# A change to a kernel

A Trainium2 kernel in raw Bass. Each change is traced through the code before it is run; then its result is given, and at the end why.

## The inputs

From the reference program:

~~~python
D_MODEL = 1024
BATCH = 1
SEQ = 512
DEPTH = 1
DEC_BATCH = 8
DEC_SEQ = 8
PAST_LEN = 2048
PAGE_SIZE = 128
HEAD_DIM = 64
D_ATTN = D_MODEL // 2
N_HEADS = D_ATTN // HEAD_DIM
N_KV_HEADS = N_HEADS // 4
GQA_GROUP = N_HEADS // N_KV_HEADS
KV_DIM = N_KV_HEADS * HEAD_DIM
N_BRANCH = 3
CMP_LEN = 32
CMP_STRIDE = 16
CMP_HIDDEN = HEAD_DIM
SEL_BLOCK = 64
N_SEL = 16
WINDOW = 512
ROT_DIM = HEAD_DIM // 4
ROPE_THETA = 500000.0
D_CONV = D_MODEL - D_ATTN
CONV_W = 3
D_MIX = D_ATTN + D_CONV
D_FF = ((8 * D_MODEL + 3 * 256 - 1) // (3 * 256)) * 256
N_IN = D_ATTN + 2 * N_BRANCH * KV_DIM + N_BRANCH * N_HEADS + 3 * D_CONV
Q_BLOCK = 64
EPS = 1e-6
NEG_INF = -1e30
SEL_BONUS = 1e3
kernel_name = 'hymba_nsa_shortconv_adaln_step'
~~~

The reference program's inputs, by name, type and shape:

~~~text
x_prompt: float32 [1, 512, 1024]
x_sample: float32 [8, 8, 1024]
cache_k_cmp: float32 [1, 160, 128, 2, 64]
cache_v_cmp: float32 [1, 160, 128, 2, 64]
cache_k_slc: float32 [1, 160, 128, 2, 64]
cache_v_slc: float32 [1, 160, 128, 2, 64]
state_k_win: float32 [1, 8, 512, 2, 64]
state_v_win: float32 [1, 8, 512, 2, 64]
state_conv: float32 [1, 8, 2, 512]
page_table: int32 [8, 16]
c_prompt: float32 [1, 1024]
c_sample: float32 [8, 1024]
w_ada: float32 [1, 1024, 6144]
b_ada: float32 [1, 6144]
ln1_g: float32 [1, 1024]
w_in: float32 [1, 1024, 2840]
q_norm_g: float32 [1, 64]
k_norm_g: float32 [1, 3, 64]
pe_cmp: float32 [1, 32, 64]
w_ck1: float32 [1, 2048, 64]
w_ck2: float32 [1, 64, 64]
w_cv1: float32 [1, 2048, 64]
w_cv2: float32 [1, 64, 64]
w_conv: float32 [1, 3, 512]
attn_out_g: float32 [1, 512]
conv_out_g: float32 [1, 512]
w_o: float32 [1, 1024, 1024]
ln2_g: float32 [1, 1024]
w_gu: float32 [1, 1024, 5632]
w_down: float32 [1, 2816, 1024]
~~~

## The kernel

This version passes the check below. Parts that the changes do not touch are left out, as marked.

~~~python
from contextlib import ExitStack
import concourse.bass as bass
import numpy as np
from concourse import mybir
ALU = mybir.AluOpType
ACT = mybir.ActivationFunctionType
AX = mybir.AxisListType.X
F32 = mybir.dt.float32
F32R = mybir.dt.float32r
I32 = mybir.dt.int32
U32 = mybir.dt.uint32
D = 1024
SEQ, NB, NQ = 512, 8, 8
TS = NB * NQ
TOK = SEQ + TS
HALF = TOK // 2
HD, NH, NKV, G = 64, 8, 2, 4
# ... lines 18 to 23 left out
NFT = NF // 128
NC1 = 30
NSEL_FREE = 13
LIFT, TIE = 2.0 ** 64, 1e-30
EPS = 1e-6
NEG = -1e30
QS = HD ** -0.5
WR = 4
CR = 4
TM = [128, 128, 128, 128, TS]
WIDE = TOK + TS
DN_ORDER = (4, 0, 1, 2, 3)
DN_KC = ((0, 1, 2, 3, 4, 5), (4, 3, 2, 1, 0, 5))
KEPT = NFT + 6
TQ, TKC, TVC, TKS, TVS, TKW, TVW, TG, TEND = 0, 512, 640, 768, 896, 1024, 1152, 1280, 1304
# ... lines 39 to 45 stand in the diff
HEADS_AT_ONCE = (4, 2, 1, 1)
STEPS = [(t, br, tuple(range(i, i + HEADS_AT_ONCE[t]))) for t in range(4) for br in range(2) for i in range(0, G, HEADS_AT_ONCE[t])]
NST = len(STEPS)
FIRST = [[s for s in range(NST) if STEPS[s][0] == t][0] for t in range(4)] + [NST]
# ... lines 50 to 60 stand in the diff
CONV_SCALE, SAMPLE_OUT, SAMPLE_SQUARE, ADA_ROWS, MOD_TURN, MOD_COLS, GATES, ROOT = 8, 9, 13, 14, 17, 18, 17, 22
def constants():
    c = np.zeros((128, C_END), np.float32)
    p = np.arange(128)
    c[:, C_ID:C_ID + 128] = np.eye(128)
    inv = np.float32(500000.0) ** (-np.arange(8, dtype=np.float32) * np.float32(2.0) / np.float32(16))
    def cs(pos):
        ang = pos.astype(np.float32)[:, None] * inv[None, :]
        return np.concatenate([np.cos(ang), np.sin(ang)], 1)
    for t in range(5):
        c[:, C_ROPE + 16 * t:C_ROPE + 16 * t + 16] = cs(t * 128 + p if t < 4 else PAST + p % NQ)
    c[:, C_ROPEC:C_ROPEC + 16] = cs(p * 16 + 31)
    c[:, C_CAUS + 384:C_CAUS + 512] = np.where(p[None, :] <= p[:, None], 0, NEG)
# ... lines 74 to 80 left out
    for gp in range(4):
# ... lines 82 to 92 left out
def plan_banks():
    start, ring, wide, low_ring, extra = [], [], [], [], []
# ... lines 95 to 111 left out
    for n in range(3):
        for m in range(4):
            ring += [("cv", n, m, h) for h in range(2)]
            if n == 2:
                if m < 2:
                    ring += [("xt", 16 + m, i) for i in range(4)]
                if m in (1, 2):
                    ring.append(("pre", 15 + m))
                if m == 0:
                    ring += [("qT", g) for g in range(4)] + [("kct", 0)]
                if m == 1:
                    ring.append(("cS", 0))
                if m in (2, 3):
                    ring.append(("cmp", 14 + m))
                if m == 2:
                    ring.append(("cPT", 0))
                if m == 3:
                    ring.append(("imp", 0))
    ring += [("kct", 1), ("ulast",), ("kTn",)]
    pairs = len(ring)
    def turned(gp, c):
        return [("T", gp, c, b) for b in range(2)]
    ring += turned(0, 0) + [("yss", 0)] + turned(0, 1) + [("yss", 1)]
    wide += [("cO", 0)]
    for gp in range(4):
        more = gp < 3
        ring += [("S", gp, 0)] + turned(gp, 2) + [("S", gp, 1)]
        ring += [("cS", gp + 1)] * more
        ring += turned(gp, 3) + [("S", gp, 2)] + turned(gp, 4) + [("kct", 2)] * (gp == 0) + [("S", gp, 3)]
        ring += [("cPT", gp + 1)] * more
        ring += [("S", gp, 4), ("Sn", gp)]
# ... lines 143 to 154 stand in the diff
            low_ring += [("pcPT", CMP_TURN[s], hh) for hh in range(2)]
        if s in Q_TURN:
            low_ring.append(("qP", Q_TURN[s]))
        if LAG <= s < NST + LAG:
            low_ring += [("pPT", s - LAG, k) for k in range(2)]
        if s in CMP_SCORE:
            low_ring += [("pcS", CMP_SCORE[s], k) for k in range(2)]
        if s in OUT_SUM:
            low_ring.append(("ss", OUT_SUM[s]))
        if s == MOD_TURN:
            low_ring.append(("mod", 1))
    wide += [("pO", t) for t in range(4)]
    extra += [("ada", 2), ("ada", 1)]
    before = len(ring)
    ring += [("wo", 0, 0), ("wo", 0, 1), ("oT", 4), ("ss", 3)]
    ring += [("wo", 0, t) for t in range(2, 5)]
    for t in range(6):
        if t < 5:
            ring.append(("wo", 1, t))
        if t == 5:
            ring += [("gu", 0, x, 0) for x in range(2)]
        if t:
            ring += [("hT", t - 1, h) for h in range(2)]
    for i, h in GU_ORDER[1:]:
        ring += [("gu", i, x, h) for x in range(2)]
    ring += [("dn", n, t) for n in range(2) for t in DN_ORDER]
    at, used = {}, [0] * 8
    for keys, banks in ((start, (0, 1, 2, 3, 4, 5, 7)), ([("ada", 0)], (6,)), ([("cmp", 15)], (7,)),
                        ([("in", n, t) for n in range(3) for t in range(5)], range(8)),
                        (ring[:pairs], (0, 1, 2, 3, 4, 5)), (ring[pairs:before], (0, 1, 2, 3, 4)),
                        (low_ring, (0, 1, 2, 3, 4)), (extra, (5,)),
                        (ring[before:], (0, 1, 2, 3, 4, 5)), (wide, (6, 7))):
        for i, k in enumerate(keys):
# ... lines 188 to 200 left out
def decoder_kernel(nc, a, o):
    at = plan_banks()
    chunks = plan_weights()
    chunk_of = {k: i for i, (k, _) in enumerate(chunks)}
    with ExitStack() as ctx:
        place = {}
        def sb(name, cols, dt=F32, parts=128):
            place[name] = -(-nc.sbuf_base // 32) * 32
            return ctx.enter_context(nc.sbuf_tensor(name, [parts, cols], dt))
# ... lines 210 to 217 left out
        cst = sb("cst", C_END)
        hbuf = sb("hbuf", 8 * TOK)
        hT = hbuf[:, :].rearrange("p (k n) -> p k n", k=8)
        kTc = hbuf[:, 0:2048].rearrange("p (b s n) -> p b s n", b=2, s=2)
        pT = hbuf[:, 2048:4096].rearrange("p (s n) -> p s n", s=16)
        pTn = hbuf[0:TS, 4096:4352].rearrange("p (x n) -> p x n", x=2)
        ppT = [hbuf[:, c:c + 512].rearrange("p (k n) -> p k n", k=4) for c in (0, 512, 3072, 3584)]
        ppTc = hbuf[0:PNC, 1024:2048].rearrange("p (h n) -> p h n", h=8)
        proj = sb("proj", 5 * TEND)
        pj = proj[:, :].rearrange("p (t n) -> p t n", t=5)
        xs = proj[:, 0:5 * D].rearrange("p (t n) -> p t n", t=5)
        wring = sb("wring", WR * 2048)
        wch = wring[:, :].rearrange("p (r k n) -> p r k n", r=WR, k=4)
        arena = sb("arena", NFT * TOK)
# ... lines 232 to 235 left out
        late = arena[:, CR * 2048:NFT * TOK]
        hcT = late[:, 0:4 * TOK].rearrange("p (f n) -> p f n", f=4)
        ssb, wsb = late[:, 0:2112], late[:, 2112:2688]
        pTw = late[:, 2688:3200].rearrange("p (s n) -> p s n", s=4)
        x1t = late[:, 2688:3712].rearrange("p (s n) -> p s n", s=2)
        osm = late[0:TS, 0:1536].rearrange("p (h c n) -> p h c n", h=8, c=3)
        otmp, sqo = late[:, 1536:2048], late[:, 2048:2560]
        ulr = pj[TS:TS + 18, 4, 0:512]
        uvT = sb("uvT", 4 * TOK)
# ... lines 245 to 249 left out
        crow, scrow = hbuf[0:9, 2 * D:3 * D], hbuf[0:9, D:2 * D]
        ptf = hbuf[0:NB, 0:128]
        sgb = uvT[:, 0:2 * TOK].rearrange("p (s n) -> p s n", s=2)
        yt = uvT[:, 2 * TOK:2 * TOK + 1024].rearrange("p (s n) -> p s n", s=2)
        mem = sb("mem", 4 * TOK + 2048 + 7168)
        vTt = mem[:, 0:4 * TOK]
        vT = vTt.rearrange("p (f n) -> p f n", f=4)
        att = mem[:, 4 * TOK + 2048:]
        w1v = att[:, 0:2048].rearrange("p (x j r h) -> p x j r h", x=2, j=8, r=2)
        gbc = att[:, 5120:7168].rearrange("p (s n) -> p s n", s=2)
        rk1, yrs = att[:, 2048:2948], att[:, 4864:5440]
        kTn = att[:, 3584:3712].rearrange("p (x n) -> p x n", x=2)
        kcT = [att[:, c:c + 128] for c in (4096, 4224, 4352, 4480, 4608, 4736, 3712, 3840, 3968)]
        kcm = att[:, 4864:6016].rearrange("p (b n) -> p b n", b=9)
        vcm = att[:, 6016:7168].rearrange("p (b n) -> p b n", b=9)
        nrm_room = [(att[:, 4096:4608], att[:, 4608:4864]), (uvT[:, 2088:2216], uvT[:, 2216:2280])]
        xcmp = [z.rearrange("p (j k c) -> p j k c", j=8, k=2) for z in
                (uvT[:, 0:2048], vTt[:, 0:2048], uvT[:, 0:512], uvT[:, 512:1024])]
        arows = sb("arows", 1536)
# ... lines 269 to 277 stand in the diff
        cT = sb("cT", 256)
        stT = sb("stT", 64)
        modt = sb("modt", 288)
        mod = modt[:, :].rearrange("p (l x k b) -> p l x k b", l=2, x=2, k=8)
        gains = sb("gains", 256)
        ulast = sb("ulast", 72)
        gat = sb("gat", 120)
        gate = gat[:, :].rearrange("p (t h c) -> p t h c", t=5, h=8)
# ... lines 286 to 292 stand in the diff
        half = slv[:, 0:2 * NC].rearrange("p (k n) -> p k n", k=2)
        slu = slv[:, 256:256 + 2 * NC].rearrange("p (k n) -> p k n", k=2)
        orows = uvT[:, 0:4 * 192]
        orow = orows[:, :].rearrange("p (g c n) -> p g c n", g=4, c=3)
        pti = sb("pti", 16, I32, parts=NB)[:, :]
        idx = sb("idx", 8, U32)
        idh = sb("idh", 16, U32)
        pebt = sb("pebt", 2, parts=64)
        pct = sb("pct", 8 * PNC)
        pcp = pct[:, :].rearrange("p (h n) -> p h n", h=8)
        epst = sb("epst", 1)
        ident = cst[:, C_ID:C_ID + 128]
        ws = pairs_at("ws", mem, 0, 8192)[:, :].rearrange("p (s x n) -> p s x n", s=2, x=2)
        hhi = pairs_at("hhi", hbuf, 0, 8 * TOK)[:, :].rearrange("p (k n) -> p k n", k=8)
        ws1 = [[pairs_at(f"ws1_{i}_{x}", z, c0, 2048)[:, :] for x, (z, c0) in enumerate(places)]
               for i, places in enumerate((((arena, 4096), (arena, 6144)), ((mem, 4 * TOK + 4096), (arena, 0))))]
        h1hi = [z[:, WIDE * k:WIDE * k + WIDE] for n, z in
                [(n, pairs_at(f"h1hi_{i}", z, c0, n * WIDE)) for i, (n, z, c0) in enumerate(
# ... lines 311 to 317 left out
        dn_hi = [pairs_at(f"dn_hi{i}", z, c0, 4 * WIDE)[:, :].rearrange("p (k n) -> p k n", k=4)
                 for i, (z, c0) in enumerate(((hbuf, 0), (cst, C_ROPE)))]
        dn_lo = [[(k0, n, pairs_at(f"dn_lo{i}_{k0}", z, c0, n * SEQ)[:, :].rearrange("p (k n) -> p k n", k=n))
                  for k0, n, z, c0 in places]
                 for i, places in enumerate((((0, 4, hbuf, 4 * WIDE),), ((0, 2, mem, 8192), (2, 2, proj, 5 * D))))]
        first_hi = [pairs_at(f"first_hi{k}", z, c0, WIDE)[:, :].rearrange("p (k n) -> p k n", k=1)
                    for k, (z, c0) in enumerate(((arows, 0), (uvT, 2 * TOK)))] + [dn_hi[0][:, k:k + 1] for k in (2, 3)]
        first_lo = [pairs_at(f"first_lo{k}", z, c0, SEQ)[:, :].rearrange("p (k n) -> p k n", k=1)
                    for k, (z, c0) in enumerate(((arows, WIDE), (selb, 0)))] + [dn_lo[0][0][2][:, k:k + 1] for k in (2, 3)]
        in_tail, dn_tail = selb[0:TS, :], sgb[0:TS, 0, 0:512]
        qP = [z[:, t] for z in [pairs_at(f"qP{i}", tile, c0, 2048)[:, :].rearrange("p (t y g n) -> p t y g n", t=2, y=2, g=4)
                                for i, (tile, c0) in enumerate(((mem, 4 * TOK + 2048), (arena, 0)))] for t in range(2)]
        kP = [pairs_at(f"kP{y}", tile, c0, 1024)[:, :].rearrange("p (x n) -> p x n", x=2)
              for y, (tile, c0) in enumerate(((mem, 4 * TOK + 2048 + 2560), (arena, 4096)))]
        kcP = pairs_at("kcP", sb("kcP_room", 64), 0, 64)[:, :].rearrange("p (y n) -> p y n", y=2)
# ... lines 333 to 347 left out
        (cleared, scrow_ready, x_square, x_root, xn_ready, hT_ready, u_end_ready, y_ready, y_square, y_inv,
# ... lines 349 to 352 left out
         h1_hi, halves_ready, first_high, first_low, ada_read, kp_high, kp_low, qp_high, in_tail_ready, dn_tail_ready) = (sem(n) for n in (
# ... lines 354 to 357 left out
            "h1_hi halves_ready first_high first_low ada_read kp_high kp_low qp_high in_tail_ready dn_tail_ready").split())
        def ps(key):
            return bank[at[key][0]]
        def want_free(eng, key):
            b, n = at[key]
            if n:
                eng.wait_ge(bank_free[b], n)
        def want_filled(eng, key):
            b, n = at[key]
            eng.wait_ge(bank_filled[b], n + 1)
        def want_emptied(eng, key):
            b, n = at[key]
            eng.wait_ge(bank_free[b], n + 1)
        def fills(ins, key):
            ins.then_inc(bank_filled[at[key][0]], 1)
# ... lines 373 to 393 left out
        def high(copy, dst, src):
            return copy(dst, src)
# ... lines 396 to 453 left out
        def probs(s, k, j):
            w = 128 * (STEPS[s][0] + 1)
            return psb[(2 * s + k) % 8][:, w * j:w * j + w]
        def column(s, k, j):
            return 8 * (s % 4) + k * len(STEPS[s][2]) + j
        block = ctx.enter_context(nc.Block())
        @block.sync
        def _(sp):
# ... lines 462 to 464 left out
            def load(i):
# ... lines 466 to 506 left out
                if kind == "wo" and kh == 0:
                    for k in range(NKV):
# ... lines 509 to 584 left out
            for b in range(NB):
                sp.dma_start(late[NQ * b:NQ * b + NQ, 0:1536].rearrange("q (h n) -> q h n", h=8),
# ... lines 587 to 592 left out
            for n in range(2):
                for i, t in enumerate(DN_ORDER):
# ... lines 595 to 600 left out
        def _(pool):
# ... lines 602 to 620 left out
            for i, (name, b, last) in enumerate(caches):
                if i >= CR:
                    want_filled(pool, caches[i - CR][2])
                if i == 2:
                    hidden_load(0)
                    hidden_load(1)
                    for x, w in enumerate(("w_ck2", "w_cv2")):
# ... lines 628 to 667 left out
            for s in range(NST):
                t, br, gs = STEPS[s]
                pool.wait_ge(p_recip, s + 1)
                for k in range(NKV):
                    for j, g in enumerate(gs):
                        c, h, z = column(s, k, j), G * k + g, probs(s, k, j)
                        pool.tensor_scalar(z, z, pinv[:, c:c + 1], gate[:, t, h, 1 + br:2 + br], ALU.mult, ALU.mult).then_inc(p_scaled, 1)
                if s == GATES:
                    want_filled(pool, ("pS", GATES, 0))
# ... lines 677 to 691 left out
        def spread_chunks(copy, u, i, n):
            key = ("xt", u, i)
            for k in range(2):
                ins = copy(xcmp[u % 2 + (0 if u < 16 else 2)][64 * (i % 2):64 * (i % 2) + 64, 4 * (i // 2):4 * (i // 2) + 4, k, 0:n],
# ... lines 696 to 698 left out
        def _(act):
# ... lines 700 to 706 left out
            for name, n in (("ln1_g", 8), ("ln2_g", 8), ("attn_out_g", 4), ("conv_out_g", 4)):
                dst, src = rowb[r0:r0 + n, :], a[name].rearrange("l (k p) -> (l k) p", p=128)
                if name == "attn_out_g":
                    dst = dst.rearrange("g (k d) -> g k d", k=NKV)
                    src = a[name].rearrange("l (k g d) -> (l g) k d", k=NKV, g=G)
# ... lines 712 to 719 left out
            def spread(u):
                for i in (0, 2):
# ... lines 722 to 724 left out
                    spread_chunks(act.copy, u, i, CH if u < 16 else PCH)
            def second_chunks(u):
# ... lines 727 to 730 left out
                act.copy(half[:, :, 0:m], ps(("pre", u))[64:128, 0:2 * n].rearrange("p (k c) -> p k c", k=2)[:, :, 1:n]
# ... lines 732 to 738 left out
            def first_hidden(k):
                act.wait_ge(h1_mod, min(k + 1, 4))
                high(act.copy, h1hi[k][:, 0:TOK], hT[:, k]).then_inc(h1_hi, 1)
            def high_job1(j):
                if j >= 2:
                    job1_read(act, j - 2)
                for key, raw, hi, lo in job1_parts(j):
                    weights(act, key)
                    ins = high(act.copy, hi, raw)
# ... lines 748 to 753 left out
            def sample_tail(n):
# ... lines 755 to 758 left out
                act.copy(in_tail[:, 0:w], ps(("in", n, 4))[TS:2 * TS, 0:w]).then_inc(in_tail_ready, 1)
            spread(0)
            for u in range(16):
                if u < 15:
                    spread(u + 1)
                if 2 <= u <= 6:
# ... lines 765 to 768 left out
                    act.activation(hbuf[0:TM[t], 0:D], xs[0:TM[t], t, :], ACT.Square, accum_out=small[0:TM[t], t:t + 1]
# ... lines 770 to 780 left out
                for t in X_AT.get(u, ()):
                    want_filled(act, ("xT", t, 1))
                    frees(act.copy(hT[:, 4:8, 128 * t:128 * t + TM[t]],
# ... lines 784 to 798 left out
            for n in (0, 2):
# ... lines 800 to 805 left out
                for t in range(4):
# ... lines 807 to 811 left out
                    frees(act.copy(dst, src), ("in", n, t))
# ... lines 813 to 815 left out
            for m in range(4):
                if m == 2:
                    high_job1(8)
                for h in range(2):
                    want_filled(act, ("cv", 0, m, h))
                    frees(act.copy(hcT[:, m, HALF * h:HALF * h + HALF], ps(("cv", 0, m, h))[:, 0:HALF]), ("cv", 0, m, h))
            for j in range(9, 12):
                high_job1(j)
            def turned_blocks(i):
                want_filled(act, ("kct", i))
                nb, m = (4, NC) if i < 2 else (1, PNC)
                for b in range(4 * i, 4 * i + nb):
                    c0 = 128 * (b - 4 * i)
                    ins = act.copy(kcT[b][:, 0:m], ps(("kct", i))[:, c0:c0 + m])
# ... lines 830 to 833 left out
            def cmp_turned(gp):
# ... lines 835 to 837 left out
                frees(act.copy(ctb, ps(("cPT", gp))[0:NC, 0:128]), ("cPT", gp))
            def cmp_rows(gp):
                want_filled(act, ("cO", gp))
                for i in range(4):
                    r = slice(32 * i, 32 * i + 32)
                    ins = act.copy(orow[r, gp, 0, :], ps(("cO", gp))[r, 64 * (i % 2):64 * (i % 2) + 64])
# ... lines 844 to 858 left out
                    act.activation(gat[0:TS, 96:120], pj[0:TS, 4, TG:TEND], ACT.Exp, scale=-1.0).then_inc(gate_exp, 1)
                if m == 2:
                    second_chunks(17)
                    hidden(17)
                    cmp_turned(0)
            def key_part(gp, c):
                want_filled(act, ("T", gp, c, 0))
                if c >= 2:
                    want_filled(act, ("S", gp, c - 2))
                elif gp:
                    want_filled(act, ("S", gp - 1, c + 3))
                frees(act.copy(kTc[:, 0, c % 2, :], ps(("T", gp, c, 0))[:, :]), ("T", gp, c, 0))
# ... lines 871 to 876 stand in the diff
            frees(act.copy(ulr, ps(("ulast",))[0:18, :]), ("ulast",))
            for h in range(2):
                key_part(0, h)
                if h == 0:
                    nrm(2)
                want_filled(act, ("yss", h))
                frees(act.activation(yrs[:, HALF * h:HALF * h + HALF], ps(("yss", h))[:, 0:HALF], ACT.Sqrt,
                                     bias=epst[:, 0:1], scale=1.0 / 512), ("yss", h))
            for gp in range(4):
                more = gp < 3
                key_part(gp, 2)
                if more:
                    cmp_exp(gp + 1)
                key_part(gp, 3)
                key_part(gp, 4)
                if gp == 0:
                    turned_blocks(2)
                    want_emptied(act, ("kct", 2))
# ... lines 895 to 900 stand in the diff
                for i in (0, 2, 4):
                    want_filled(act, ("PT", gp, i))
                    dst = pTw if i == 4 else pT[:, 4 * i:4 * i + 4, :]
                    frees(act.copy(dst, ps(("PT", gp, i))[:, :].rearrange("p (s n) -> p s n", s=4)), ("PT", gp, i))
                if more:
# ... lines 906 to 918 stand in the diff
                act.activation(sqo, ps(("pO", t))[:, :], ACT.Square).then_inc(a_square, 1)
            for s in range(NST + LAG):
                if s < NST:
                    for k in range(NKV):
                        want_emptied(act, ("pS", s, k))
                        for j in range(len(STEPS[s][2])):
                            z, c = probs(s, k, j), column(s, k, j)
                            act.activation(z, z, ACT.Exp, bias=pmin[:, c:c + 1], scale=-1.0, accum_out=psum[:, c:c + 1]).then_inc(p_soft, 1)
                if s in CMP_TURN:
                    t = CMP_TURN[s]
                    for hh in range(2):
                        want_filled(act, ("pcPT", t, hh))
                        frees(act.copy(ppTc[:, 4 * hh:4 * hh + 4, :],
                                       ps(("pcPT", t, hh))[0:PNC, :].rearrange("p (h n) -> p h n", h=4)), ("pcPT", t, hh))
                if s in Q_TURN:
                    queries_high(Q_TURN[s])
                if s in OUT_COPY:
                    t = OUT_COPY[s]
                    want_filled(act, ("ss", t))
                    frees(act.copy(ssr[:, 128 * t:128 * t + 128], ps(("ss", t))[:, 0:128]), ("ss", t))
                if s >= LAG:
                    v = s - LAG
                    n = len(STEPS[v][2]) * (STEPS[v][0] + 1)
                    for k in range(NKV):
                        key = ("pPT", v, k)
                        want_filled(act, key)
                        frees(act.copy(ppT[(2 * v + k) % 4][:, 0:n, :], ps(key)[:, 0:128 * n].rearrange("p (k n) -> p k n", n=128)), key)
                if s in CMP_EXP:
                    cmp_prob(CMP_EXP[s])
# ... lines 948 to 959 left out
            def second_half(t):
# ... lines 961 to 967 left out
                for k0, n, z, _ in hlo_at[1:]:
                    ins = high(act.copy, hhi[:, k0:k0 + n, cols], z[:, :, cols])
                ins.then_inc(h_high, 1)
            def high_job(j):
# ... lines 972 to 974 left out
                for key, (raw, hi, lo) in zip(keys, job_parts(j)):
                    weights(act, key)
                    ins = high(act.copy, hi, raw)
# ... lines 978 to 980 left out
                elif j > NFT and j != KEPT:
# ... lines 982 to 987 left out
                    for raw, hi, lo in job_acts(j):
                        ins = high(act.copy, hi[:, :, 0:TOK], raw)
                    ins.then_inc(hi_ready, 1)
            def first_acts(k0, k1):
                for k in range(k0, k1):
# ... lines 993 to 995 left out
                    high(act.copy, hi[:, :, 0:TOK], raw).then_inc(first_high, 1)
            for t in range(6):
                if t < 5:
# ... lines 999 to 1001 left out
                    act.activation(late[0:TM[t], 0:D], xs[0:TM[t], t, :], ACT.Square, accum_out=small[0:TM[t], 16 + t:17 + t]
# ... lines 1003 to 1025 left out
            def down_tail(n):
# ... lines 1027 to 1029 left out
                act.copy(dn_tail, ps(("dn", n, 4))[TS:2 * TS, :]).then_inc(dn_tail_ready, 1)
# ... lines 1031 to 1037 left out
        def _(dve):
# ... lines 1039 to 1293 left out
            def cmp_select(gp):
                link(dve.tensor_reduce(sel32[:, 1:31], rk1.rearrange("p (j i) -> p j i", j=NC1), AX, ALU.add))
                link(dve.tensor_scalar(sel32[:, 1:31], sel32[:, 1:31], NSEL_FREE - 0.5, NEG, ALU.is_gt, ALU.mult))
                link(dve.tensor_copy(selb[:, 128 * gp:128 * gp + 128].rearrange("p (j c) -> p j c", j=32),
# ... lines 1298 to 1363 left out
            def scores(gp, c):
                key = ("S", gp, c)
                if c < 4:
                    m = selb[:, 128 * gp:128 * gp + 128].unsqueeze(1).to_broadcast([128, 4, 128])
# ... lines 1368 to 1372 left out
            def cmp_shifted(t):
                if t:
                    want_filled(dve, ("pcPT", t - 1, 1))
                mb = cst[:, C_CMB + PNC * t:C_CMB + PNC * (t + 1)].unsqueeze(1).to_broadcast([128, 4, PNC])
                for k in range(NKV):
                    key = ("pcS", t, k)
                    want_filled(dve, key)
                    frees(dve.tensor_tensor(pcp[:, 4 * k:4 * k + 4, :],
                                            ps(key)[:, 0:128].rearrange("p (h n) -> p h n", h=4)[:, :, 0:PNC], mb, ALU.add), key)
                    want_emptied(dve, key)
                link(dve.tensor_reduce(small[:, 160:168], pcp, AX, ALU.max))
                dve.tensor_tensor(pcp, pcp, small[:, 160:168].unsqueeze(2).to_broadcast([128, 8, PNC]), ALU.subtract
                                  ).then_inc(p_in, 1)
            def cmp_normed(t):
                dve.wait_ge(p_exp, t + 1)
                m01 = cst[:, C_CM01 + PNC * t:C_CM01 + PNC * (t + 1)].unsqueeze(1).to_broadcast([128, 8, PNC])
                link(dve.tensor_tensor(pcp, pcp, m01, ALU.mult))
                link(dve.tensor_reduce(small[:, 160:168], pcp, AX, ALU.add))
                link(dve.tensor_scalar(small[:, 160:168], small[:, 160:168], 1e-30, None, ALU.max))
                link(dve.reciprocal(small[:, 160:168], small[:, 160:168]))
                link(dve.tensor_tensor(small[:, 160:168], small[:, 160:168], gate[:, t, :, 0], ALU.mult))
                dve.tensor_tensor(pcp, pcp, small[:, 160:168].unsqueeze(2).to_broadcast([128, 8, PNC]), ALU.mult
                                  ).then_inc(p_prob, 1)
            def keys_low():
                dve.wait_ge(kp_high, 1)
                low(dve, kcP[:, 1, 0:PNC], kcT[8][:, 0:PNC], kcP[:, 0, 0:PNC]).then_inc(kp_low, 1)
                for x in range(2):
                    dve.wait_ge(kp_high, x + 2)
                    frees(low(dve, kP[1][:, x], ps(("kP", x))[:, :], kP[0][:, x]), ("kP", x))
            def queries_low(t):
                dve.wait_ge(qp_high, t + 1)
                frees(low(dve, qP[t][:, 1], ps(("qP", t))[:, :].rearrange("p (g n) -> p g n", g=4), qP[t][:, 0]), ("qP", t))
            def sample_heads(gp, x):
                key = ("O", gp, x)
                want_filled(dve, key)
                for i in range(4):
                    r = slice(32 * i, 32 * i + 32)
                    ins = dve.tensor_scalar(orow[r, gp, 1 + x, :], ps(key)[r, 64 * (i % 2):64 * (i % 2) + 64],
                                            small[r, 116 + x:117 + x], None, ALU.mult)
                frees(ins, key)
                if x:
                    want_emptied(dve, ("cO", gp))
                    want_emptied(dve, ("O", gp, 1))
                    dve.tensor_copy(small[:, 251:252], orow[:, gp, 2, 0:1]).then_inc(o_row, 1)
# ... lines 1417 to 1420 left out
            for gp in range(4):
                more = gp < 3
# ... lines 1423 to 1430 left out
                if more:
                    cmp_scores(gp + 1)
                key_part(gp, 3)
                if gp:
                    sample_heads(gp - 1, 0)
                scores(gp, 2)
                key_part(gp, 4)
                if more:
                    cmp_probs(gp + 1)
                if gp:
                    sample_heads(gp - 1, 1)
                scores(gp, 3)
                scores(gp, 4)
                nm = cst[:, C_NEW + 64 * gp:C_NEW + 64 * gp + 64]
                masked(("Sn", gp), ssb[:, 2048:2112], ps(("Sn", gp))[:, 0:64], nm, 4)
                frees(masked(("Sn", gp), wsb[:, 512:576], ps(("Sn", gp))[:, 64:128], nm, 6), ("Sn", gp))
# ... lines 1447 to 1453 stand in the diff
                    cmp_groups(gp + 1)
                    cmp_importance(gp + 1)
                    cmp_rank(gp + 1)
                for i in (1, 3, 5):
                    key = ("PT", gp, i)
                    if i == 5:
                        evac(key, pTn, ps(key)[0:TS, 0:256].rearrange("p (x n) -> p x n", x=2))
                    else:
                        evac(key, pT[:, 4 * i:4 * i + 4, :], ps(key)[:, :].rearrange("p (s n) -> p s n", s=4))
                    if i == 1 and more:
                        cmp_select(gp + 1)
# ... lines 1465 to 1479 stand in the diff
                dve.reciprocal(pinv[:, c], psum[:, c]).then_inc(p_recip, 1)
            def out_raw(t):
                key = ("pO", t)
                dve.wait_ge(a_square, t + 1)
                frees(dve.tensor_tensor(oT[:, :, 128 * t:128 * t + 128], ps(key)[:, :].rearrange("p (g n) -> p g n", g=G),
                                        colT[:, 16:20].unsqueeze(2).to_broadcast([128, G, 128]), ALU.mult), key)
            def sample_out():
                dve.wait_ge(rows_back, 128)
                ov = pj[0:TS, 4, 0:512].rearrange("p (h d) -> p h d", h=8)
                ot = otmp[0:TS, :].rearrange("p (h d) -> p h d", h=8)
                for x in range(3):
                    cf = gate[0:TS, 4, :, x:x + 1].to_broadcast([TS, 8, 64])
# ... lines 1492 to 1495 left out
                        dve.tensor_tensor(ov, ov, ot, ALU.add).then_inc(attn_ready, 1)
            for s in range(NST + 1):
                if s < NST:
                    t, _, gs = STEPS[s]
                    w = 128 * (t + 1)
                    for k in range(NKV):
                        key = ("pS", s, k)
                        want_filled(dve, key)
                        if s >= 4:
                            want_filled(dve, ("pPT", s - 4, k))
                        for j in range(len(gs)):
                            c = column(s, k, j)
# ... lines 1508 to 1515 stand in the diff
                    cmp_shifted(CMP_EXP[s])
                if s in CMP_NORM:
                    cmp_normed(CMP_NORM[s])
                if s == CONV_SCALE:
                    scale_conv()
                if s == SAMPLE_OUT:
                    sample_out()
                if s == ADA_ROWS:
                    ada_rows(1)
                if s == MOD_COLS:
                    mod_cols(1)
                if s in OUT_SUM:
# ... lines 1528 to 1531 left out
            dve.tensor_scalar(otmp[0:TS, :].rearrange("p (g k d) -> p g k d", g=G, k=NKV),
                              pj[0:TS, 4, 0:512].rearrange("p (k g d) -> p g k d", g=G, k=NKV), small[0:TS, 20:21], None, ALU.mult
# ... lines 1534 to 1555 left out
            def first_half(t):
# ... lines 1557 to 1563 left out
                link(high(dve.tensor_copy, hhi[:, 0:4, cols], z[:, :, cols]))
# ... lines 1565 to 1599 left out
            for h in range(2):
# ... lines 1601 to 1603 left out
                for k0, n, z, zl in dst:
# ... lines 1605 to 1615 left out
                    link(high(dve.tensor_copy, hhi[:, k0:k0 + n, SEQ:TOK], w))
# ... lines 1617 to 1655 left out
        def _(pe):
# ... lines 1657 to 1659 left out
            def products(dst, pairs, first, last):
                for k, ((sh, sl), (mh, ml)) in enumerate(pairs):
# ... lines 1662 to 1665 left out
            def products_tail(dst, pairs, first, last):
                for k, (s, (mh, ml)) in enumerate(pairs):
# ... lines 1668 to 1897 left out
            for x, c in enumerate((TKS, TKW)):
# ... lines 1899 to 1933 left out
                    want_free(pe, key)
                    pe.wait_ge(s_exp, 2 * gp + (1 if i < 4 else 2))
                    if i < 5:
                        src = wsb[:, 0:512] if i == 4 else ssb[:, 512 * i:512 * i + 512]
                        for s in range(4):
                            ins = turn(ps(key)[:, 128 * s:128 * s + 128], src[:, 128 * s:128 * s + 128])
                    else:
                        turn(ps(key)[0:TS, 0:128], ssb[:, 2048:2112])
                        ins = turn(ps(key)[0:TS, 128:256], wsb[:, 512:576])
                    fills(ins, key)
            def values(gp):
                for i in range(6):
# ... lines 1946 to 1952 stand in the diff
                        pe.wait_ge(win_loaded[1], 32 * (gp + 1))
                    if x:
                        vv = [wnd[:, 1, b, :].rearrange("p (s n) -> p s n", s=4) for b in range(2)]
                        pp, ns, vc = pTw, 4, TVW
                    else:
                        vv = [cache(pe, 18 + 4 * gp + b) for b in range(2)]
                        pp, ns, vc = pT, 16, TVS
                    for s in range(ns):
                        for b in range(2):
                            r = slice(64 * b, 64 * b + 64)
                            pe.matmul(ps(key)[r, 0:128], pp[:, s, r], vv[b][:, s, :], start=s == 0, stop=False)
                    for b in range(2):
# ... lines 1965 to 1969 left out
            def turn_prompt_keys():
                for x, c in enumerate((TKS, TKW)):
                    key = ("kP", x)
                    want_free(pe, key)
                    for t in range(4):
                        ins = turn(ps(key)[:, 128 * t:128 * t + 128], pj[:, t, c:c + 128])
                    fills(ins, key)
            def turn_prompt_queries(t):
                key = ("qP", t)
                want_free(pe, key)
                for g in range(G):
                    ins = turn(ps(key)[:, 128 * g:128 * g + 128], pj[:, t, 128 * g:128 * g + 128])
                fills(ins, key)
            def side_by_side(dst, t, g, keys):
                for y, (a_, b_) in enumerate(((0, 1), (1, 0), (0, 0))):
                    for k in range(NKV):
                        r = slice(64 * k, 64 * k + 64)
                        ins[k] = pe.matmul(dst[k], qP[t][r, a_, g, :], keys[b_][r], start=y == 0, stop=y == 2)
            ins = [None, None]
            def prompt_cmp_products(t):
                pe.wait_ge(kp_low, 1)
                want_emptied(pe, ("qP", t))
                for k in range(NKV):
                    want_free(pe, ("pcS", t, k))
                for g in range(G):
                    side_by_side([ps(("pcS", t, k))[:, 32 * g:32 * g + 32] for k in range(NKV)], t, g,
# ... lines 1996 to 2001 stand in the diff
                key = ("yss", h)
                want_free(pe, key)
                for m in range(4):
                    last = pe.matmul(ps(key)[:, 0:HALF], cst[:, C_ONE:C_ONE + 128], hcT[:, m, HALF * h:HALF * h + HALF],
                                     start=m == 0, stop=m == 3)
                fills(last, key)
            want_emptied(pe, ("kct", 1))
            want_emptied(pe, ("kTn",))
            for gp in range(4):
                more = gp < 3
                score(gp, 0)
                turn_keys(gp, 2)
                score(gp, 1)
                if more:
                    cmp_scores(gp + 1)
                turn_keys(gp, 3)
                score(gp, 2)
                turn_keys(gp, 4)
                if gp == 0:
                    turn_blocks(2)
                score(gp, 3)
                if more:
# ... lines 2024 to 2040 stand in the diff
                want_free(pe, key)
                pe.wait_ge(a_square, t + 1)
                for g in range(G):
# ... lines 2044 to 2062 stand in the diff
                    for hh in range(2):
                        key = ("pcPT", t, hh)
                        want_free(pe, key)
                        for j in range(4):
                            last = turn(ps(key)[0:PNC, 128 * j:128 * j + 128], pcp[:, 4 * hh + j, :])
                        fills(last, key)
                if s in CMP_VALUE:
                    t = CMP_VALUE[s]
                    key = ("pO", t)
                    want_free(pe, key)
                    for hh in range(2):
                        want_emptied(pe, ("pcPT", t, hh))
                    for g in range(G):
                        for k in range(NKV):
                            pe.matmul(ps(key)[64 * k:64 * k + 64, 128 * g:128 * g + 128], vcm[0:PNC, 8, 64 * k:64 * k + 64],
                                      ppTc[:, G * k + g, :], start=g == 0, stop=False)
                if s in Q_TURN:
                    turn_prompt_queries(Q_TURN[s])
                if LAG <= s < NST + LAG:
                    v = s - LAG
                    t, _, gs = STEPS[v]
                    for k in range(NKV):
                        key = ("pPT", v, k)
                        want_free(pe, key)
                        for j in range(len(gs)):
                            pe.wait_ge(p_scaled, SOFT[v] + len(gs) * k + j + 1)
# ... lines 2089 to 2092 left out
                if s > LAG:
                    v = s - LAG - 1
                    t, br, gs = STEPS[v]
                    for k in range(NKV):
                        want_emptied(pe, ("pPT", v, k))
                    for j, g in enumerate(gs):
                        for kk in range(t + 1):
                            for k in range(NKV):
                                c0 = (TVS, TVW)[br] + 64 * k
# ... lines 2102 to 2106 left out
                if s in CMP_SCORE:
                    prompt_cmp_products(CMP_SCORE[s])
                if s in OUT_SUM:
                    sum_squares(OUT_SUM[s])
                if s in ADA1_AT:
                    ada_step(1, ADA1_AT[s])
# ... lines 2113 to 2177 left out
            def down(n, t, j, ks, first, last):
# ... lines 2179 to 2181 left out
                if t == 4:
                    return products_tail(dst, [(acts[k][0][:, SEQ:WIDE], w[i]) for i, k in enumerate(ks)], first, last)
                return products(dst, [((acts[k][0][:, cols], acts[k][1][:, cols]), w[i]) for i, k in enumerate(ks)], first, last)
# ... lines 2185 to 2217 left out
_OUTS += [(f"p_{n}", (1, 1, SEQ, NKV, HD)) for n in ("k_cmp", "v_cmp", "k_slc", "v_slc", "k_win", "v_win")]
_OUTS += [("p_conv", (1, 1, 2, 512))]
_OUTS += [(f"s_{n}", (1, NB, NQ, NKV, HD)) for n in ("k_cmp", "v_cmp", "k_slc", "v_slc")]
_OUTS += [(f"s_{n}", (1, NB, SEQ, NKV, HD)) for n in ("k_win", "v_win")]
# ... lines 2222 to 2228 left out
    arrays, ins, outs = {}, {}, {}
# ... lines 2230 to 2233 left out
        ins[name] = nc.dram_tensor(f"in_{name}", x.shape, _mybir.dt.from_np(x.dtype), kind="ExternalInput").ap()
# ... lines 2235 to 2239 left out
~~~

## The check

Each version is built for the chip and then run in the instruction-level simulator with its race detector on. The run must end, and the outputs must be finite and agree with the reference within bounds. A version can fail by a data race, a semaphore race, a deadlock, NaN or inf, wrong values, a read of memory that it has not written, or a refusal by the build. The simulator fills memory that was never written with NaN and refuses most reads of bytes that still belong to an earlier tile.

## Change 1, to the kernel above

~~~diff
--- before.py
+++ after.py
@@ -39,7 +39,7 @@
 C_ID, C_P8, C_ROPE, C_ROPEC, C_CAUS, C_CMB, C_CM01, C_NEW, C_WIN, C_OVL, C_TRI, C_ONE, C_END = np.cumsum(
     [0, 128, 8, 80, 16, 512, 124, 124, 256, 512, 32, 900, 128]).tolist()
 ADA_AT = {4: 0, 5: 1, 6: 2, 7: 3, 8: 4, 9: 5, 10: 6, 11: 7}
-ADA1_AT = {1: 0, 3: 1, 5: 2, 6: 3, 8: 4, 9: 5, 11: 6, 13: 7}
+ADA1_AT = {2: 0, 3: 1, 5: 2, 6: 3, 8: 4, 9: 5, 11: 6, 13: 7}
 X_AT = {8: (0, 1), 9: (2, 3), 10: (4,)}
 GU_ORDER = [(0, 0), (1, 0), (0, 1), (1, 1)] + [(i, h) for i in range(2, NFT) for h in range(2)]
 ADA_COLS = [(0, 2048), (3 * D, 2048), (2 * D, 1024), (5 * D, 1024)]
@@ -50,11 +50,11 @@
 SOFT = [sum(NKV * len(x[2]) for x in STEPS[:s]) for s in range(NST + 1)]
 LAG = 3
 Q_TURN = {0: 1, 2: 2, 8: 3}
-CMP_SCORE = {1: 1, 4: 2, 10: 3}
-CMP_EXP = {2: 1, 5: 2, 11: 3}
-CMP_NORM = {3: 1, 6: 2, 12: 3}
-CMP_TURN = {1: 0, 4: 1, 7: 2, 14: 3}
-CMP_VALUE = {3: 0, 5: 1, 9: 2, 16: 3}
+CMP_SCORE = {2: 1, 5: 2, 10: 3}
+CMP_EXP = {3: 1, 6: 2, 11: 3}
+CMP_NORM = {4: 1, 7: 2, 12: 3}
+CMP_TURN = {2: 0, 5: 1, 8: 2, 14: 3}
+CMP_VALUE = {3: 0, 6: 1, 9: 2, 16: 3}
 OUT_SQUARE = {6: 0, 10: 1, 18: 2}
 OUT_SUM = {7: 0, 11: 1, 19: 2}
 OUT_COPY = {8: 0, 12: 1, 20: 2}
@@ -143,12 +143,15 @@
         if more:
             ring.append(("imp", gp + 1))
             wide.append(("cO", gp + 1))
+        else:
+            ring += [("kP", x) for x in range(2)] + [("qP", 0)] + [("pcS", 0, k) for k in range(2)]
         ring += [("PT", gp, i) for i in range(6)]
+        if not more:
+            ring += [("pS", 0, k) for k in range(2)] + [("qP", 1)] + [("pS", 1, k) for k in range(2)]
         if more:
             ring += turned(gp + 1, 0) + turned(gp + 1, 1)
         wide += [("O", gp, 0), ("O", gp, 1)]
-    low_ring += [("kP", x) for x in range(2)] + [("qP", 0)] + [("pcS", 0, k) for k in range(2)]
-    for s in range(NST + LAG + 1):
+    for s in range(2, NST + LAG + 1):
         if s < NST:
             low_ring += [("pS", s, k) for k in range(2)]
         if s in CMP_TURN:
@@ -269,9 +272,10 @@
         stc = arows[0:16, 512:1024]
         rowb = sb("rowb", 128, parts=52)
         winb = mem[:, 4 * TOK:4 * TOK + 2048]
+        selb = sb("selb", 512)
         wnd = winb.rearrange("p (x b n) -> p x b n", x=2, b=2)
-        psb = [late[:, 2688:3200], late[:, 3200:3712], hbuf[:, 2048:2560], hbuf[:, 2560:3072], hbuf[:, 4096:4608]]
-        psb += [winb[:, 512 * i:512 * i + 512] for i in range(3)]
+        psb = [winb[:, 0:512], winb[:, 512:1024], late[:, 3200:3712], selb[:, :], hbuf[:, 2048:2560], hbuf[:, 2560:3072],
+               hbuf[:, 4096:4608], winb[:, 1024:1536]]
         ssr = late[:, 3712:4224]
         w2 = sb("w2", 128, parts=64)
         colT = sb("colT", 52)
@@ -286,7 +290,6 @@
         small = sb("small", 256)
         psum, pinv, pmin = small[:, 128:160], small[:, 176:208], small[:, 208:240]
         hss, hrt = sb("hss", NORM_COL[-1]), sb("hrt", NORM_COL[-1])
-        selb = sb("selb", 512)
         sel32 = sb("sel32", 32)
         imps = sb("imps", NC1)
         slv = late[0:64, 2304:2816]
@@ -871,6 +874,13 @@
             def cmp_prob(t):
                 act.wait_ge(p_in, t + 1)
                 act.activation(pct[:, :], pct[:, :], ACT.Exp, scale=QS).then_inc(p_exp, 1)
+            def queries_high(t):
+                want_filled(act, ("qP", t))
+                high(act.copy, qP[t][:, 0], ps(("qP", t))[:, :].rearrange("p (g n) -> p g n", g=4)).then_inc(qp_high, 1)
+            def prompt_keys_high():
+                for x in range(2):
+                    want_filled(act, ("kP", x))
+                    high(act.copy, kP[0][:, x], ps(("kP", x))[:, :]).then_inc(kp_high, 1)
             cmp_rows(0)
             turned_blocks(1)
             want_filled(act, ("ulast",))
@@ -895,6 +905,9 @@
                     high(act.copy, kcP[:, 0, 0:PNC], kcT[8][:, 0:PNC]).then_inc(kp_high, 1)
                 if more:
                     cmp_turned(gp + 1)
+                else:
+                    prompt_keys_high()
+                    queries_high(0)
                 act.wait_ge(s_min, gp + 1)
                 act.activation(ssb, ssb, ACT.Exp, bias=small[:, 112:113], scale=-1.0, accum_out=small[:, 114:115]).then_inc(s_exp, 1)
                 act.activation(wsb, wsb, ACT.Exp, bias=small[:, 113:114], scale=-1.0, accum_out=small[:, 115:116]).then_inc(s_exp, 1)
@@ -906,13 +919,6 @@
                     key_part(gp + 1, 0)
                     key_part(gp + 1, 1)
                     cmp_rows(gp + 1)
-            def queries_high(t):
-                want_filled(act, ("qP", t))
-                high(act.copy, qP[t][:, 0], ps(("qP", t))[:, :].rearrange("p (g n) -> p g n", g=4)).then_inc(qp_high, 1)
-            for x in range(2):
-                want_filled(act, ("kP", x))
-                high(act.copy, kP[0][:, x], ps(("kP", x))[:, :]).then_inc(kp_high, 1)
-            queries_high(0)
             cmp_prob(0)
             def out_square(t):
                 want_filled(act, ("pO", t))
@@ -1447,7 +1453,10 @@
                 want_emptied(dve, ("Sn", gp))
                 dve.tensor_reduce(small[:, 112:113], small[:, 104:109], AX, ALU.min)
                 dve.tensor_reduce(small[:, 113:114], small[:, 109:111], AX, ALU.min).then_inc(s_min, 1)
-                if gp == 3:
+                if not more:
+                    keys_low()
+                    queries_low(0)
+                    cmp_shifted(0)
                     dve.wait_ge(bias_loaded, 64)
                     ada_rows(2)
                 if more:
@@ -1465,15 +1474,8 @@
                 if more:
                     key_part(gp + 1, 0)
                     key_part(gp + 1, 1)
-                else:
-                    keys_low()
-                    queries_low(0)
-                    cmp_shifted(0)
                 dve.wait_ge(s_exp, 2 * gp + 2)
                 link(dve.reciprocal(small[:, 116:118], small[:, 114:116]))
-            for x in range(2):
-                sample_heads(3, x)
-            cmp_normed(0)
             def inverse_sums(s):
                 dve.wait_ge(p_soft, SOFT[s + 1])
                 c = slice(column(s, 0, 0), column(s, 0, 0) + NKV * len(STEPS[s][2]))
@@ -1508,8 +1510,13 @@
                             ins = dve.tensor_tensor_reduce(probs(s, k, j), ps(key)[:, w * j:w * j + w], cst[:, C_CAUS + 512 - w:C_CAUS + 512],
                                                            -QS, 3e38, ALU.add, ALU.min, pmin[:, c:c + 1])
                         frees(ins, key)
+                if s == 0:
+                    cmp_normed(0)
                 if s:
                     inverse_sums(s - 1)
+                if s == 1:
+                    for x in range(2):
+                        sample_heads(3, x)
                 if s in Q_TURN:
                     queries_low(Q_TURN[s])
                 if s in CMP_EXP:
@@ -1946,7 +1953,7 @@
                     want_emptied(pe, ("PT", gp, i))
                 for x in range(2):
                     if gp == 3 and x:
-                        prompt_cmp_products(0)
+                        prompt_scores(1)
                     key = ("O", gp, x)
                     want_free(pe, key)
                     if x:
@@ -1996,6 +2003,19 @@
                                  [kcP[:, y, :] for y in range(2)])
                 for k in range(NKV):
                     fills(ins[k], ("pcS", t, k))
+            def prompt_scores(s):
+                t, br, gs = STEPS[s]
+                w = 128 * (t + 1)
+                want_emptied(pe, ("qP", t))
+                if t == 0:
+                    want_emptied(pe, ("kP", br))
+                for k in range(NKV):
+                    want_free(pe, ("pS", s, k))
+                for j, g in enumerate(gs):
+                    side_by_side([ps(("pS", s, k))[:, w * j:w * j + w] for k in range(NKV)], t, g,
+                                 [kP[y][:, br, 0:w] for y in range(2)])
+                for k in range(NKV):
+                    fills(ins[k], ("pS", s, k))
             for h in range(2):
                 turn_keys(0, h)
                 pe.wait_ge(y_square, 4)
@@ -2024,17 +2044,22 @@
                     cmp_turn(gp + 1)
                 score(gp, 4)
                 score_new(gp)
+                if not more:
+                    turn_prompt_keys()
+                    turn_prompt_queries(0)
                 ada_step(2, 2 * gp)
                 if more:
                     cmp_values(gp + 1)
                 ada_step(2, 2 * gp + 1)
+                if not more:
+                    prompt_cmp_products(0)
                 turn_probs(gp)
                 if more:
                     turn_keys(gp + 1, 0)
                     turn_keys(gp + 1, 1)
                 else:
-                    turn_prompt_keys()
-                    turn_prompt_queries(0)
+                    prompt_scores(0)
+                    turn_prompt_queries(1)
                 values(gp)
             def sum_squares(t):
                 key = ("ss", t)
@@ -2044,19 +2069,9 @@
                     last = pe.matmul(ps(key)[:, 0:128], cst[:, C_ONE:C_ONE + 128], sqo[:, 128 * g:128 * g + 128],
                                      start=g == 0, stop=g == G - 1)
                 fills(last, key)
-            for s in range(NST + LAG + 1):
-                if s < NST:
-                    t, br, gs = STEPS[s]
-                    w = 128 * (t + 1)
-                    if t == 0:
-                        want_emptied(pe, ("kP", br))
-                    for k in range(NKV):
-                        want_free(pe, ("pS", s, k))
-                    for j, g in enumerate(gs):
-                        side_by_side([ps(("pS", s, k))[:, w * j:w * j + w] for k in range(NKV)], t, g,
-                                     [kP[y][:, br, 0:w] for y in range(2)])
-                    for k in range(NKV):
-                        fills(ins[k], ("pS", s, k))
+            for s in range(2, NST + LAG + 1):
+                if 2 <= s < NST:
+                    prompt_scores(s)
                 if s in CMP_TURN:
                     t = CMP_TURN[s]
                     pe.wait_ge(p_prob, t + 1)
~~~

### Trace

1. The diff, in order.
   - `ADA1_AT`: first key 1→2.
   - `CMP_SCORE`, `CMP_EXP`, `CMP_NORM`, `CMP_TURN`, `CMP_VALUE`: keys shifted for some of tiles 0 to 2. `Q_TURN`, `OUT_SUM` and `OUT_COPY` are unchanged.
   - `plan_banks`: `kP`, `qP 0`, `pcS 0`, `pS 0`, `qP 1` and `pS 1` move into `ring` around `PT` of gp 3; `low_ring` starts at s=2.
   - `psb`: new slots in `winb`, `late` and `selb`; `selb` is allocated earlier at the same size.
   - ACT: `prompt_keys_high` and `queries_high(0)` move before the exponentials of gp 3.
   - DVE: `keys_low`, `queries_low(0)` and `cmp_shifted(0)` move before the `PT` evacuations. `cmp_normed(0)` moves to s=0 and `sample_heads(3, x)` to s=1.
   - PE: `prompt_scores` is factored out. Steps 0 and 1 run around `values(3)`, and the loop starts at s=2.

2. Step list. `HEADS_AT_ONCE = (4, 2, 1, 1)` gives s=0,1 for t=0, s=2..5 for t=1, s=6..13 for t=2 and s=14..21 for t=3, so NST=22. Does the loop from 2 lose a key? The smallest shifted keys are 2. `Q_TURN` 0 is served by `turn_prompt_queries(1)` before `values(gp)`, and pPT starts at LAG=3. Nothing is lost.

3. Does PE fill in ring order at gp 3? Ring: S4, Sn, kP0, kP1, qP0, pcS0 (two), PT0..5, pS0 (two), qP1, pS1 (two). PE: `score_new`, `turn_prompt_keys`, `turn_prompt_queries(0)`, `prompt_cmp_products(0)`, `turn_probs`, `prompt_scores(0)`, `turn_prompt_queries(1)`, then `prompt_scores(1)` inside `values`. The orders agree.

4. Banks at gp 3. The body of the assignment is among the lines left out; the printed `for i, k in enumerate(keys)` over a bank tuple is read as cyclic. The ring after `pairs` has 6 + 26 + 25 + 25 = 82 keys before gp 3. That gives kP0 (94) bank 4, kP1 bank 0, qP0 bank 1, pcS0 banks 2 and 3, PT0..5 banks 4,0,1,2,3,4, pS0 banks 0,1, qP1 bank 2, and pS1 banks 3,4. Can PT0 be blocked? It needs kP0 freed by `keys_low`, which needs `kp_high` 2. ACT raises that in `prompt_keys_high` before `act.wait_ge(s_min, gp + 1)`. PT3 needs pcS0 freed by `cmp_shifted(0)`, which DVE runs before its `PT` evacuations; PE fills pcS0 before `turn_probs`. No cycle here.

5. New `psb` slots. Step 0 writes `winb[0:1024]`, the x=0 window pages. DVE waits for `("pS", 0, k)`, filled after `turn_keys(3, 4)`, and TensorE matmuls complete in program order, as the Trainium skill's TensorE page says. Slot 7, `winb[1024:1536]`, first used at s=3, holds the x=1 page; pS 3 is filled after `values(3)`. Slot 3 is `selb`, first written at s=1 by DVE after its own `scores(3, c)` reads, which its wait `want_emptied(dve, ("Sn", gp))` at gp 3 covers. Slot 2, `late[:, 3200:3712]`, lies past `pTw`, which ends at 3200. These close.

6. `kP`: `rk1` is `att[2048:2948]` and kP0 is `att[2560:3584]`. Is `rk1` still read? `cmp_select(3)` runs in gp 2 before DVE's `evac` of PT 3 and 5, and `values(2)` waits for those before PE reaches gp 3. Closed. kP1 is at `arena` 4096; the definition of `cache` is left out, so its slot cannot be settled from printed lines.

7. DVE's moved items. `cmp_normed(0)` at s=0 waits `p_exp` 1; ACT runs `cmp_prob(0)` before its step loop. `sample_heads(3, x)` at s=1 waits for O(3,1), filled by PE after `prompt_scores(1)`; DVE has already passed pS 1. pO 0 follows O(3,0) in bank 6 and is first needed at s=3. Closed.

8. `low_ring` by hand, index mod 5 giving the bank:
   - s=2: pS2 0,1; pcPT0 2,3; qP2 4; pcS1 5,6.
   - s=3: pS3 7,8; pPT0 9,10.
   - s=4: pS4 11,12; pPT1 13,14.
   - s=5: pS5 15,16; pcPT1 17,18; pPT2 19,20; pcS2 21,22.
   - s=6: pS6 23,24; pPT3 25,26.
   - s=7: pS7 27,28; pPT4 29,30; ss0 31.
   - s=8: pS8 32,33; pcPT2 34,35; qP3 36; pPT5 37,38.

9. Early trips. At s=3, pPT(0,1) (10, bank 0) needs pcS(1,0) (5) freed. That is `cmp_shifted(1)` at DVE s=3, after pS3, which PE has already filled. At s=6, pPT(3,1) (26, bank 1) needs pcS(2,0) (21), freed at DVE s=6 after pS6. Both proceed.

10. Trip s=8. qP3 has index 36, bank 1; the previous key in bank 1 is 31, ss0. PE runs `want_free(pe, key)` for `("qP", 3)`, so it waits until ss0 is emptied. Who empties ss0? Only the printed `frees(act.copy(ssr[:, 128 * t:128 * t + 128], ps(("ss", t))[:, 0:128]), ("ss", t))`, under `if s in OUT_COPY`, and `OUT_COPY` has 8: 0. Is that reached first? ACT's order in a trip is exponentials, `CMP_TURN`, then `if s in Q_TURN: queries_high(Q_TURN[s])`, and only then `OUT_COPY`. `queries_high(3)` begins with `want_filled(act, ("qP", t))`.

11. So at s=8 ACT waits for qP3 to be filled; PE, before filling it, waits for ss0 to be freed; the freeing copy stands behind ACT's wait. ScalarE's queue is strict FIFO by the Trainium skill's PSUM page, so the copy cannot pass. DVE stops too, at `queries_low(3)` on `qp_high` 4.

12. Did the earlier plan meet this? Its `low_ring` began with five keys for kP, qP0 and pcS0, and pcPT2 stood at s=7. There ss0 is index 43 (bank 3) and qP3 is 46 (bank 1), whose predecessor 41 is pPT(4,0), emptied by ACT at s=7. Moving `CMP_TURN` of tile 2 from 7 to 8 puts pcPT2 between ss0 and qP3, making the distance exactly five. A constant offset in the cyclic assignment would not change that distance.

13. Remaining places: `CMP_VALUE` 1 at s=6 precedes the first t=1 value product (v=2, also s=6) in PE's loop body, so the start flag comes first. `ppTc` is rewritten only after the next `pcPT` fill, behind its readers on PE. No further fault.

14. Weighing: the cycle at s=8 holds on every schedule, given cyclic bank assignment. No race shown by the printed lines precedes it; the kP1 slot stays open. The forecast is that the kernel stops at step 8 with PE and ACT waiting on each other over bank 1.

Verdict before the run: it deadlocks (chance of passing: 9 in 100).

### Result

The version deadlocked.

~~~text
DeadlockException: Deadlock detected!
simulate(): machine quiescent with 39 timeline(s) still parked — deadlock:
  core 0 I-1366: parked on SemWait { wait: SyncWait { sync_type: semaphore, id: 101, ant_name: Some("bank_filled1"), wait_mode: sem_ge_imm, wait_value: Some(56), wait_reg: None }, receive_overhead_ns: 8 }
  core 0 I-241: parked on SemWait { wait: SyncWait { sync_type: semaphore, id: 212, ant_name: Some("ada_read"), wait_mode: sem_ge_imm, wait_value: Some(19), wait_reg: None }, receive_overhead_ns: 0 }
[cut]
~~~

## Trying a fix

Step 10 of the trace found this fault. By count from the printed plan, `bank_filled1` at 56 is likely ACT's wait for `("qP", 3)`; PE cannot fill that key while `("ss", 0)` holds bank 1. A repair can let ACT empty `ss` before `queries_high(3)`; the message is cut.

~~~diff
--- before.py
+++ after.py
@@ -937,10 +937,10 @@
                         frees(act.copy(ppTc[:, 4 * hh:4 * hh + 4, :],
                                        ps(("pcPT", t, hh))[0:PNC, :].rearrange("p (h n) -> p h n", h=4)), ("pcPT", t, hh))
-                if s in Q_TURN:
-                    queries_high(Q_TURN[s])
                 if s in OUT_COPY:
                     t = OUT_COPY[s]
                     want_filled(act, ("ss", t))
                     frees(act.copy(ssr[:, 128 * t:128 * t + 128], ps(("ss", t))[:, 0:128]), ("ss", t))
+                if s in Q_TURN:
+                    queries_high(Q_TURN[s])
                 if s >= LAG:
                     v = s - LAG
~~~

PE fills `ss` 0 in trip 7, so ACT's copy in trip 8 frees bank 1 before ACT waits for `qP` 3. No bank key moves, and the only trip shared by `Q_TURN` and `OUT_COPY` is 8. After `qP` 3 the low ring keeps its old sequence, whose distances passed before. The risk is a hidden race over the new `psb` slots, `kP` or left-out waits, which the deadlock may have hidden; passing is still more likely. Chance of passing: 77 in 100.

The patched version passed the check.

The run confirms that the swap removes the deadlock and that no race shows in the simulator; the patched version was not run on a chip. It cures the fault with no new wait and keeps the change whole. In trip 8 the `qP` 3 copy now starts after the `ss` copy. The first try's "By count from the printed plan" is false: lines 95 to 111 are left out, so the printed plan does not give a count, and that the wait for 56 is ACT's wait for `qP` 3 is inferred from the trace. Its words "whose distances passed before" do not hold for the four keys right after `qP` 3: by the cyclic count, pPT(5,0), pPT(5,1), pS(9,0) and pS(9,1) now follow pS 8 and pcPT 2 in their banks, where they followed pPT(4,1), ss 0 and pS 8 in the earlier plan. The run of the patched version shows no fault there.

## Why change 1 failed

The rule is that a key is filled only after its predecessor in the bank is emptied, so the engine that empties the predecessor must do so before it waits for the key. It follows from `want_free` and `want_filled`, over a cyclic plan. Before the change the predecessor was a pPT key that ACT empties a trip earlier. A chip would hang too, since the waits are in the program (not run).

The trace in hindsight. Steps 8, 10 and 11 decided it, and they hold. A recount of the ring before gp 3 (82 keys), of `low_ring` and of the earlier plan in step 12 gives the same numbers. Steps 4, 8 and 12 rested on the left-out assignment body, taken as cyclic; the deadlock and the pass of the patched version agree with it. Step 5 rested on the left-out `turn_keys`, and step 6 left the kP1 slot at `arena` 4096 open. The patched version touches neither, and its run showed no fault there in the simulator.

To carry over. When keys move within a cyclic PSUM bank plan, recount which key precedes each later key in its bank, and check that the engine which must empty that predecessor does so before it waits for the later key.
